# A change to a kernel

A Trainium2 kernel in raw Bass. Each change is traced through the code before it is run; then its result is given, and at the end why.

## The inputs

From the reference program:

~~~python
D_MODEL = 1024
BATCH = 1
SEQ = 256
DEPTH = 2
GRID_W = 64
N_HEADS = 16
N_KV_HEADS = 4
HEAD_DIM = D_MODEL // N_HEADS
GROUP = N_HEADS // N_KV_HEADS
Q_BLOCK = 128
ROPE_THETA = 10000.0
ATTN_QKV = N_HEADS * HEAD_DIM + 2 * N_KV_HEADS * HEAD_DIM
GLA_HEADS = 4
GLA_DK = D_MODEL // 2 // GLA_HEADS
GLA_DV = D_MODEL // GLA_HEADS
GLA_QK = GLA_HEADS * GLA_DK
GLA_V = GLA_HEADS * GLA_DV
GATE_RANK = 16
GATE_TAU = 16.0
GLA_CHUNK = 64
GLA_IN = 2 * GLA_QK + 2 * GLA_V + 2 * GATE_RANK
D_FF = 4 * D_MODEL
N_MIXERS = 2
N_ATTN = (DEPTH + 1) // 2
N_GLA = DEPTH // 2
EPS = 1e-6
N_ATTN_HEADS = 8
ATTN_HEAD_DIM = 64
ATTN_WIDTH = N_ATTN_HEADS * ATTN_HEAD_DIM
MOBA_BLOCK = 256
MOBA_TOPK = 3
Q_CHUNK = 16
CONV_WIDTH = 512
CONV_K = 3
N_BRANCH = 2
SPLIT_SIZES = (ATTN_WIDTH, ATTN_WIDTH, ATTN_WIDTH, CONV_WIDTH, CONV_WIDTH, CONV_WIDTH, D_MODEL, D_MODEL)
IN_COLS = sum(SPLIT_SIZES)
SPLIT_POINTS = tuple(int(s) for s in np.cumsum(SPLIT_SIZES)[:-1])
PEER_HEADS = 8
def setup_inputs(seed=0):
    out = dict(first_inputs(seed))
    for name, value in second_inputs(seed + 1).items():
        if name != "x":
            out[name + "_2"] = value
    return out
def setup_inputs(seed=0):
    import zlib
    import numpy as np
    out = dict(_drawn_inputs(seed))
    spreads = {}
    factors = {'attn_q_norm': 3.731, 'attn_k_norm': 3.43, 'norm2_g_2': 2.878, 'final_g_2': 2.91}
    for name, (base, spread) in spreads.items():
        noise = np.random.default_rng([zlib.crc32(name.encode()), seed]).standard_normal(out[name].shape)
        drawn = base * np.exp(spread * noise) if base else spread * noise
        out[name] = __import__('jax').numpy.asarray(drawn.astype(out[name].dtype))
    for name, factor in factors.items():
        out[name] = (out[name] * factor).astype(out[name].dtype)
    return out
~~~

## The kernel

This version passes the check below. Parts that the changes do not touch are left out, as marked.

~~~python
import math
from contextlib import ExitStack, contextmanager
import numpy as np
import concourse.bass as bass
from concourse import mybir
ALU = mybir.AluOpType
ACT = mybir.ActivationFunctionType
AX = mybir.AxisListType
F32 = mybir.dt.float32
F32R = mybir.dt.float32r
U32 = mybir.dt.uint32
P = 128
D = 1024
S = 256
T = S // P
KC = D // P
HALF = 512
EPS = 1e-6
SLOTS = 4
# ... lines 20 to 31 left out
PH, NKEYS, DKEY, TOPK = 8, 128, 128, 16
# ... lines 33 to 59 left out
class Stage:
    def __init__(self, nc, K, mem, name):
        K.stages += 1
        self.nc, self.K, self.mem, self.name, self.used = nc, K, mem, f"{name}{K.stages}", 0
    def sb(self, name, shape, dt=F32):
        return self.mem.enter_context(self.nc.sbuf_tensor(f"{self.name}_{name}", shape, dt))
    def ps(self, name, shape, dt=F32):
        return self.mem.enter_context(self.nc.psum_tensor(f"{self.name}_{name}", shape, dt))
    def sem(self, name):
        self.used += 1
        return self.mem.enter_context(self.nc.semaphore(f"{self.name}_{name}", num=STAGE_SEMS + self.used - 1))
    def pool_sem(self, name):
        self.K.pool_sems += 1
        return self.mem.enter_context(self.nc.semaphore(f"{self.name}_{name}",
# ... lines 74 to 79 left out
        st = Stage(nc, K, mem, name)
# ... lines 81 to 84 left out
def ring_view(K, slot, k=KC):
    return K.ring[:, slot, :].rearrange("p (k n) -> p k n", k=k)
def begin_ring(nc, K):
    K.loaded = K.used = 0
    nc.all_engine_barrier(sems_to_clear=range(K.ring_in[0].num, K.ada_out.num + 1))
def start_panels(dma, K, panels, split_done=None, first=None):
    for src, k in panels:
        before = K.loaded - SLOTS
# ... lines 93 to 98 left out
def take_panels(K, n):
    first = K.used
    K.used += n
    return range(first, first + n)
# ... lines 103 to 113 left out
def setup(nc, K, A, first_panels):
    with stage(nc, K, "setup") as st:
        rows = st.sb("rows", [KC, P])
        cols = st.ps("cols", [P, HALF])
        loaded, made, turned, gpsimd_own = map(st.sem, ("loaded", "made", "turned", "gpsimd_own"))
# ... lines 119 to 147 left out
        self.K, self.csum, self.source, self.layer, self.sum = K, csum, bias, layer, total
# ... lines 149 to 156 left out
    def tensor(self, pe, steps=range(12)):
# ... lines 158 to 172 left out
def norm(nc, K, gain=None, hT=None, out=None, panels=(), there=None):
    with stage(nc, K, "norm") as st:
        xn = st.sb("xn", [P, T, D])
        plain = gain is not None or there is not None
        rows = st.sb("rows", [P, D]) if gain is not None else there if there is not None else K.mod[:, 0, :]
# ... lines 178 to 180 left out
        squared, ms_done, std_done, scaled, xn_done, turned, hi_done, loaded, stored, dve_own = map(
# ... lines 182 to 239 left out
def between_blocks(nc, K, A, memory, csum):
    hT, rows = memory.hT, memory.shared[:, 0, :]
    with stage(nc, K, "bridge") as st:
        xn = st.sb("xn", [P, T, D])
# ... lines 244 to 247 left out
        (squared, ms_done, std_done, x_done, scaled, xn_done, turned, hi_done, dve_own) = map(
            st.sem, ("squared", "ms_done", "std_done", "x_done", "scaled", "xn_done", "turned", "hi_done", "dve_own"))
# ... lines 250 to 326 left out
def mlp(nc, K, hT, w_in, w_out, conditions, following=(), rows=(), scale=None):
    PAIRS = D_FF // HALF
# ... lines 329 to 331 left out
    panels = take_panels(K, 2 * PAIRS)
# ... lines 333 to 335 left out
    K.loaded = panels[0] + 2 * PAIRS
# ... lines 337 to 339 left out
    with stage(nc, K, "mlp") as st:
# ... lines 341 to 361 left out
        with nc.Block() as block:
# ... lines 363 to 391 left out
            def _(pe):
# ... lines 393 to 397 left out
                with pe.Fori(0, TURNS) as i:
                    def first(c):
# ... lines 400 to 423 left out
            def _(act):
                with act.Fori(0, TURNS) as i:
                    def first(c):
# ... lines 427 to 455 left out
            def _(dve):
                own = Chain(dve, dve_own)
                with dve.Fori(0, TURNS) as i:
                    def first(c):
# ... lines 460 to 473 left out
                    def condition(step):
                        half, k = step // STEPS, step % STEPS
                        slot = half % 2
# ... lines 477 to 512 left out
        self.K, self.sums, self.bank, self.xn, self.squares, self.rows, self.hT = K, sums, bank, xn, squares, rows, hT
# ... lines 514 to 569 left out
        def add(t, n):
            dve.wait_ge(self.summed, 2 * t + n + 1)
            x = self.K.x[:, t, n * HALF:(n + 1) * HALF]
            dve.tensor_tensor(x, x, self.sums[:, n, t, :], ALU.add).then_inc(self.added, 1)
# ... lines 574 to 605 left out
def gla(nc, K, A, memory, csum, gain, own_panels, out_panels, following):
    KINDS = ("k", "q", "v", "v", "gate", "gate")
    PANELS = len(KINDS)
# ... lines 609 to 611 left out
    hT, shared, keysT = memory.hT, memory.shared, memory.keysT
    panels = take_panels(K, PANELS + 2)
    z0 = 2 * GLA_H * GLA_DK + 2 * GLA_H * GLA_DV
    steps = [(r, t) for r in range(2) for t in range(T)]
    order = ((0, 1, 2), (3, 2, 1))
    with stage(nc, K, "gla") as st:
# ... lines 618 to 630 left out
        with ExitStack() as early:
            def first(name, shape):
                return early.enter_context(nc.sbuf_tensor(f"{st.name}_{name}", shape, F32))
# ... lines 634 to 676 left out
        with nc.Block(no_gpsimd_drain=True) as block:
# ... lines 678 to 979 left out
            def _(dve):
# ... lines 981 to 1043 left out
                def normalise(half):
                    for t in range(T):
                        for h in (2 * half, 2 * half + 1):
                            ins = dve.scalar_tensor_tensor(out=o[:, t, h, :], in0=o[:, t, h, :],
                                                           scalar=rstd[:, h, t:t + 1],
                                                           in1=gate[:, t, h * GLA_DV:(h + 1) * GLA_DV], op0=ALU.mult,
                                                           op1=ALU.mult)
                        ins.then_inc(ready, 1)
# ... lines 1052 to 1086 left out
def attention(nc, K, A, memory, gain, own_panels, out_panels, following):
    PANELS, PIECES_IN, ALL, BUFFERS = 3, 12, 20, 4
    PAIRS = N_HEADS // 2
    GROUPS = ((0, 8), (1, N_KV), (0, 8))
    hT, shared, keysT = memory.hT, memory.shared, memory.keysT
    panels = take_panels(K, PANELS + 2)
    scale = HD ** -0.5
    with stage(nc, K, "attn") as st:
        w = Parts(st.mem, nc, st.name, [P, BUFFERS, PIECE])
        side = Tables(st, K)
        rows = st.sb("rows", [P, D])
# ... lines 1098 to 1119 left out
        (scored, shift_done, exp_done, normed, turned, moved, pv_done, o_hi, o_moved, dve_own) = map(
            st.sem, ("scored", "shift_done", "exp_done", "normed", "turned", "moved", "pv_done", "o_hi", "o_moved",
                     "dve_own"))
# ... lines 1123 to 1146 left out
        with nc.Block(no_gpsimd_drain=True) as block:
# ... lines 1148 to 1162 left out
            def _(pe):
# ... lines 1164 to 1175 left out
                def score(pair):
                    if pair == 0:
                        pe.wait_ge(taken, 2)
                        pe.wait_ge(v_moved, T)
                    if pair in (0, 1):
                        pe.wait_ge(moved_in, 2 * T)
                    else:
                        pe.wait_ge(exp_done, 4 * (pair - 1))
                    if pair == 4:
                        pe.wait_ge(moved_in, 3 * T)
                    for t in range(T):
                        for h in (2 * pair, 2 * pair + 1):
                            mm = pe.matmul(score_of(h)[:, t, :], head(qT, h, h // 2)[:, t * P:(t + 1) * P],
                                           head(kT, h, h // 4), start=True, stop=True)
                    mm.then_inc(scored, 1)
# ... lines 1191 to 1254 left out
            def _(act):
# ... lines 1256 to 1270 left out
                def take_values():
                    for t in range(T):
                        act.activation(v[:, t, :], sums[:, 1, t, N_KV * HD:2 * N_KV * HD],
                                       ACT.Copy).then_inc(v_moved, 1)
# ... lines 1275 to 1278 left out
                def move_in(g):
                    for t in range(T):
                        act.wait_ge(turned_in, T * g + t + 1)
                        to = kT[:] if g == 1 else qT[:, 2 * g:2 * g + 4, :]
                        act.activation(to[:, :, t * P:(t + 1) * P],
                                       turned_bank(g, t).rearrange("p (k n) -> p k n", k=4),
                                       ACT.Copy).then_inc(moved_in, 1)
# ... lines 1286 to 1295 left out
                def move(pair):
# ... lines 1297 to 1299 left out
                    act.activation(probsT[:, slots_of(pair), :, :].rearrange("p h t n -> p h (t n)"), more[:, 2:4, :],
                                   ACT.Copy).then_inc(moved, 1)
                def high(pair):
                    act.wait_ge(pv_done, pair + 1)
                    act.activation(hT.hi[:, pair, :], o_of(pair), ACT.Copy).then_inc(o_hi, 1)
# ... lines 1305 to 1337 left out
            def _(dve):
# ... lines 1339 to 1401 left out
                def maximum(pair):
                    dve.wait_ge(scored, pair + 1)
# ... lines 1404 to 1407 left out
                def normalise(pair):
                    dve.wait_ge(exp_done, 4 * (pair + 1))
                    c = slice(4 * pair, 4 * pair + 4)
                    own(dve.reciprocal(inverse[:, c], total[:, c]))
                    a = probs[:, slots_of(pair), :, :].rearrange("p h t n -> p (h t) n")
                    dve.tensor_tensor(a, a, inverse[:, c].unsqueeze(2).to_broadcast([P, 4, S]),
                                      ALU.mult).then_inc(normed, 1)
# ... lines 1415 to 1444 left out
def block_one(nc, K, A, memory):
# ... lines 1446 to 1448 left out
    def wide(w, panels):
        return [(columns(w, n), KC) for n in panels]
    def pairs(layer, numbers):
        w_in, w_out = A.mlp_w_in[layer], A.mlp_w_out[layer]
# ... lines 1453 to 1461 left out
    norm(nc, K, gain(0, 0), hT=hT, panels=wide(w_qkv, (0, 2)))
    attention(nc, K, A, memory, gain(1, 0), own_panels=wide(w_qkv, (1,)),
              out_panels=wide(w_o, range(2)), following=pairs(0, range(2)))
    with nc.sbuf_tensor("csum0", [P, ADA], F32) as csum:
        mlp(nc, K, hT, A.mlp_w_in[0], A.mlp_w_out[0], conditions(0, csum), following=wide(w_gla, (1, 0, 2, 3)),
            rows=[(memory.shared[:, 0, :], gain(0, 1).partition_broadcast(P))])
        norm(nc, K, hT=hT, there=memory.shared[:, 0, :])
        gla(nc, K, A, memory, csum, gain(1, 1), own_panels=wide(w_gla, (4, 5)),
            out_panels=wide(A.gla_w_o[0], range(2)), following=pairs(1, range(2)))
    with nc.sbuf_tensor("csum1", [P, ADA], F32) as csum:
        mlp(nc, K, hT, A.mlp_w_in[1], A.mlp_w_out[1], conditions(1, csum), following=wide(A.w_in_2[0], range(SLOTS)),
            rows=[(memory.shared[:, 0, :], A.final_norm.rearrange("(a n) -> a n", a=1).partition_broadcast(P)),
# ... lines 1474 to 1480 left out
        self.K = K
# ... lines 1482 to 1485 left out
        own = Chain(pool, self.own_sem)
# ... lines 1487 to 1489 left out
        own(pool.affine_select(out=far[:], in_=far[:], compare_op=ALU.is_ge, fill=MASKED, base=0,
                               pattern=[[P, T], [-1, S]], channel_multiplier=1))
        own(pool.iota(self.few[:], pattern=[[1, TOPK]], base=0, channel_multiplier=0))
        own(pool.tensor_copy(self.K.places[:], self.few[:]))
def mix(nc, K, A, l, hT, shared, keysT, own_panels, following):
    kinds = ["q", "k", "v", "b", "c", "h", 0, 1, 2, 3]
    PANELS = len(kinds)
    panels = take_panels(K, PANELS + 2)
# ... lines 1498 to 1502 left out
    with stage(nc, K, "mix") as st:
# ... lines 1504 to 1519 left out
        scores = st.ps("scores", [P, 2, HALF])
# ... lines 1521 to 1526 left out
        (scored, bias_done, shift_done, exp_done, normed, turned_probs, moved, pv_done, o_hi, o_moved, merged, gated,
         back, dve_own) = map(
            st.sem, ("scored", "bias_done", "shift_done", "exp_done", "normed", "turned_probs", "moved", "pv_done",
# ... lines 1530 to 1537 left out
        with nc.Block(no_gpsimd_drain=True) as block:
            @block.sync
            def _(sp):
                sp.dma_start(conv_rows[:], conv_w).then_inc(small_in, 16)
                sp.dma_start(K.mod[:, 0, :], A.norm2_g_2[l:l + 1, :].partition_broadcast(P)).then_inc(K.mod_in, 16)
                sp.wait_ge(K.ada_out, 16 * (l + 1))
                sp.dma_start(K.mod[:, 1, :], row_of(K, l, SHIFT2)).then_inc(K.mod_in, 16)
# ... lines 1545 to 1567 left out
            def _(pe):
                def score_pair(h):
# ... lines 1570 to 1574 left out
                    for t in range(T):
                        for a in (h, h + 1):
                            mm = pe.matmul(score_of(a)[:, t, :], head("q", a)[:, t * P:(t + 1) * P], head("k", a),
                                           start=True, stop=True)
                            if t == T - 1:
                                mm.then_inc(scored, 1)
# ... lines 1581 to 1609 left out
                for slot in range(4 * PANELS):
# ... lines 1611 to 1613 left out
                    pe.wait_ge(split_done, slot + 1)
# ... lines 1615 to 1630 left out
                    if slot == 0:
                        pe.wait_ge(small_in, 16)
                        pe.transpose(scores[:, 0, 0:12], conv_rows[:], K.ident[0:12, 0:12]).then_inc(cols_done, 1)
# ... lines 1634 to 1670 left out
            def _(act):
                def split(p):
                    i, c = panels[p // 4], p % 4
                    if c == 0:
                        act.wait_ge(K.ring_in[i % SLOTS], arrived(i))
                    if p >= BUFFERS:
                        act.wait_ge(piece_used, p - BUFFERS + 1)
                    act.activation(w.hi[:, p % BUFFERS, :], K.ring[:, i % SLOTS, c * PIECE:(c + 1) * PIECE],
                                   ACT.Copy).then_inc(hi_done, 1)
# ... lines 1680 to 1701 left out
                def move(h):
# ... lines 1703 to 1705 left out
                    act.activation(probsT[:, h % 2, :, :], turn, ACT.Copy).then_inc(moved, 1)
                def hi_of(pair):
                    act.wait_ge(pv_done, 2 * pair + 2)
                    act.activation(ya.hi[:, pair, :], o, ACT.Copy).then_inc(o_hi, 1)
                def move_keys(n):
                    act.wait_ge(keys_turned, n + 1)
                    act.activation(keysT[:, 4 * n:4 * n + 4, :],
                                   scores[:, n % 2, :].rearrange("p (m n) -> p m n", m=4),
                                   ACT.Copy).then_inc(keys_moved, 1)
                for p in range(4 * PANELS + 8):
                    split(p)
                    if p == 3:
                        act.wait_ge(cols_done, 1)
                        act.activation(conv_cols[:].rearrange("p k c -> p (k c)"), scores[:, 0, 0:12],
                                       ACT.Copy).then_inc(cols_moved, 1)
# ... lines 1721 to 1733 left out
                    if p == 4 * PANELS + 3:
                        act.wait_ge(conv_done, 1)
                        act.activation(yc.hi, turned["c"][:], ACT.Copy).then_inc(conv_hi, 1)
# ... lines 1737 to 1740 left out
            def _(dve):
# ... lines 1742 to 1747 left out
                def maximum(h):
                    dve.wait_ge(scored, h + 1)
# ... lines 1750 to 1757 left out
                def normalise(h):
                    dve.wait_ge(exp_done, T * (h + 1))
                    c = slice(T * h, T * h + T)
                    own(dve.reciprocal(inverse[:, c], total[:, c]))
                    a = probs[:, h % 2, :, :]
                    dve.tensor_tensor(a, a, inverse[:, c].unsqueeze(2).to_broadcast([P, T, S]),
                                      ALU.mult).then_inc(normed, 1)
# ... lines 1765 to 1793 left out
def experts(nc, K, A, l, shared, keysT, following=()):
    VS = 8
    UNITS = T * PH
    LAST = UNITS - 1
# ... lines 1798 to 1806 stand in the diff
        xn = st.sb("xn", [P, T, D])
# ... lines 1808 to 1814 stand in the diff
        place_f = st.sb("place_f", [P, 2, 2, TOPK])
        sums, left = (st.sb(n, [P, 2, TOPK * TOPK]) for n in ("sums", "left"))
        best_at = st.sb("best_at", [P, 2, TOPK], U32)
        half = st.sb("half", [P, 2, 2, TOPK], U32)
        half_f = st.sb("half_f", [P, 2, 2, TOPK])
        hot = st.sb("hot", [P, 4 * TOPK, TOPK])
# ... lines 1821 to 1825 left out
        ssq, base, std, rstd = (st.sb(n, [P, 2 * T]) for n in ("ssq", "base", "std", "rstd"))
        diagonal = [st.sb(f"diagonal{n}", [P, TOPK, P]) for n in range(2)]
        factor1, scale2 = v_slot[:, 6, :], v_slot[:, 7, :]
        factor2, scaled = xn[:, 0, :], xn[:, 1, :]
        scale1 = scores[:, 0, 0:4, :].rearrange("p h n -> p (h n)")
        spare = hot[:].rearrange("p a b -> p (a b)")[:, 0:HALF]
        first = st.ps("first", [P, 2, HALF])
        second = st.ps("second", [P, 2, HALF])
        third = st.ps("third", [P, 2, HALF])
        fourth = st.ps("fourth", [P, 2, HALF])
# ... lines 1836 to 1848 stand in the diff
        (factor_in, mod_in, res_done, x_done, sq_done, base_done, std_done, scaled_x, xn_done, turned, act_moved,
         dve_moved, h2_there) = map(
            st.sem, ("factor_in", "mod_in", "res_done", "x_done", "sq_done", "base_done", "std_done", "scaled_x",
                     "xn_done", "turned", "act_moved", "dve_moved", "h2_there"))
        (q_done, q_moved, scored, scores_moved, at_ready, shift_done, e_done, dots_done, gelu_done, weight_done,
         diagonal_ready, v_used, v_by_dve, factor2_in, next_in, act_own, dve_own) = map(
            st.sem, ("q_done", "q_moved", "scored", "scores_moved", "at_ready", "shift_done", "e_done", "dots_done",
                     "gelu_done", "weight_done", "diagonal_ready", "v_used", "v_by_dve", "factor2_in", "next_in",
                     "act_own", "dve_own"))
        def u_row(n, j):
            if j < 4:
# ... lines 1860 to 1868 stand in the diff
        def v_arrived(n, j):
            return 16 * (n * TOPK // VS + j // VS + 1)
        with nc.Block() as block:
            @block.sync
            def _(sp):
                sp.wait_ge(K.ada_out, 16 * (l + 1))
# ... lines 1875 to 1883 stand in the diff
                                 ).then_inc(next_in, 16)
                    sp.dma_start(K.mod[:, 1, :], row_of(K, l + 1, SHIFT1)).then_inc(next_in, 16)
                    sp.wait_ge(at_ready, UNITS)
                    sp.dma_start(scale1, row_of(K, l + 1, SCALE1)).then_inc(next_in, 16)
                    sp.wait_ge(dots_done, UNITS * TOPK)
                    sp.wait_ge(v_in[TOPK % VS - 1], v_arrived(LAST, TOPK - 1))
                    start_panels(sp, K, following)
            @block.gpsimd
            def _(pool):
                def gather_u(n, j):
                    pool.indirect_dma_start(
                        u_row(n, j), None, rows_u,
                        bass.IndirectOffsetOnAxis(ap=at[:, n, j:j + 1], axis=0)).then_inc(u_in[j], 16)
                def gather_v(n, j):
                    pool.indirect_dma_start(
# ... lines 1899 to 1935 stand in the diff
                    for j in range(TOPK):
                        if n == LAST and j - VS in BY_DVE:
                            pool.wait_ge(v_by_dve, BY_DVE.index(j - VS) + 1)
                        else:
                            before = j + 1 - VS
                            if n == LAST and before > 0:
                                before = by_pe(before)
# ... lines 1943 to 1948 stand in the diff
            def _(dve):
                own = Chain(dve, dve_own)
                def add(t, n):
                    dve.wait_ge(res_done, 2 * t + n + 1)
# ... lines 1953 to 1964 stand in the diff
                    for f in (0, HALF):
                        dve.scalar_tensor_tensor(
                            out=xn[:, t, f:f + HALF], in0=K.x[:, t, f:f + HALF], scalar=rstd[:, t:t + 1],
                            in1=K.mod[:, 0, f:f + HALF], op0=ALU.mult, op1=ALU.mult).then_inc(scaled_x, 1)
                    for f in (0, HALF):
                        dve.wait_ge(scaled_x, 1 + 2 * t + f // HALF + 1)
                        dve.tensor_tensor(xn[:, t, f:f + HALF], xn[:, t, f:f + HALF], K.mod[:, 1, f:f + HALF],
                                          ALU.add).then_inc(xn_done, 1)
                    dve.wait_ge(turned, 2 * t + 2)
                    dve.tensor_copy(halves(h2T, 2 * t + 1),
                                    turn[t][:, 1, :].rearrange("p (k n) -> p k n", k=4)).then_inc(dve_moved, 1)
                def sixteen(*lists):
                    own.several(*(dve.max(v[:, 0:8], source) for v, _, source, _ in lists))
                    own.several(*(ins for v, place, source, spare in lists
                                  for ins in (dve.max_index(place[:, 0:8], v[:, 0:8], source),
                                              dve.match_replace(spare, v[:, 0:8], source, GONE))))
# ... lines 1981 to 1990 stand in the diff
                    own.several(dve.tensor_copy(place_f[:, 0:many], place[:, 0:many]),
                                *(dve.tensor_tensor(sums[:, i].rearrange("p (a b) -> p a b", b=TOPK),
# ... lines 1993 to 1998 stand in the diff
                                      ALU.mult).then_inc(shift_done, many)
                    own.several(dve.tensor_scalar(half[:, 0:many, 0, :], best_at[:, 0:many], 4, None,
                                                  ALU.logical_shift_right),
                                dve.tensor_scalar(half[:, 0:many, 1, :], best_at[:, 0:many], 15, None,
                                                  ALU.bitwise_and))
                    own(dve.tensor_copy(half_f[:, 0:many], half[:, 0:many]))
                    cells = hot[:, 0:2 * many * TOPK, :]
                    wanted = half_f[:, 0:many].rearrange("p i a k -> p (i a k)")
                    own(dve.tensor_tensor(cells, wanted.unsqueeze(2).to_broadcast([P, 2 * many * TOPK, TOPK]),
                                          K.places[:].unsqueeze(1).to_broadcast([P, 2 * many * TOPK, TOPK]),
                                          ALU.is_equal))
                    table = place_f[:, 0:many].rearrange("p i a k -> p (i a) k")
                    cells4 = cells.rearrange("p (g k) j -> p g k j", k=TOPK)
                    own(dve.tensor_tensor(cells4, cells4,
                                          table.unsqueeze(2).to_broadcast([P, 2 * many, TOPK, TOPK]), ALU.mult))
                    own(dve.tensor_reduce(key[:, 0:many].rearrange("p i a k -> p (i a k)"), cells, AX.X, ALU.add))
                    own(dve.scalar_tensor_tensor(out=expert_f[:, 0:many], in0=key[:, 0:many, 0, :],
                                                 scalar=float(NKEYS), in1=key[:, 0:many, 1, :], op0=ALU.mult,
                                                 op1=ALU.add))
# ... lines 2018 to 2023 stand in the diff
                                                 ALU.add, dots[:, n, j:j + 1]).then_inc(dots_done, 1)
                    dve.wait_ge(e_done, n + 1)
# ... lines 2026 to 2033 left out
                dve.wait_ge(mod_in, 16)
                dve.scalar_tensor_tensor(out=K.mod[:, 0, :], in0=scale2, scalar=1.0, in1=K.mod[:, 0, :],
# ... lines 2036 to 2051 stand in the diff
                    if n == PH + 2:
                        dve.wait_ge(v_used, TOPK * PH)
                        dve.wait_ge(factor2_in, 16)
# ... lines 2055 to 2057 left out
                dve.wait_ge(dots_done, UNITS * TOPK)
                dve.wait_ge(weight_done, UNITS)
                if following:
# ... lines 2061 to 2075 left out
                give_x(1, also)
            @block.scalar
            def _(act):
                own = Chain(act, act_own)
                def square(t, n):
                    act.wait_ge(x_done, 2 * t + n + 1)
                    own(act.activation(spare, K.x[:, t, n * HALF:(n + 1) * HALF], ACT.Square,
                                       accum_out=ssq[:, 2 * t + n:2 * t + n + 1]))
                    act.sem_inc(sq_done, 1)
                def spread(t):
                    act.wait_ge(base_done, t + 1)
                    act.activation(std[:, t:t + 1], ssq[:, 2 * t + 1:2 * t + 2], ACT.Sqrt, scale=1.0 / D,
                                   bias=base[:, t:t + 1]).then_inc(std_done, 1)
                def take_turned(t):
                    act.wait_ge(turned, 2 * t + 1)
                    act.activation(halves(h2T, 2 * t), turn[t][:, 0, :].rearrange("p (k n) -> p k n", k=4),
                                   ACT.Copy).then_inc(act_moved, 1)
                def copy_h2(t):
                    act.wait_ge(act_moved, t + 1)
# ... lines 2095 to 2117 stand in the diff
                                   accum_out=total[:, n:n + 1]).then_inc(e_done, 1)
                def weights(n):
                    act.wait_ge(dots_done, TOPK * n + TOPK)
# ... lines 2121 to 2134 left out
                move_queries(0)
                move_queries(1)
                move_scores(0)
                move_scores(1)
                copy_h2(0)
                move_queries(2)
# ... lines 2141 to 2178 stand in the diff
                    gates(n + 1)
                    weights(n - 1)
                    weights(n)
                weights(LAST)
            @block.tensor
            def _(pe):
                def residual(t, n, some):
                    if t == 0 and some.start == 0:
                        i = out_panels[n]
                        pe.wait_ge(K.ring_in[i % SLOTS], arrived(i))
                    for k in some:
                        mm = pe.matmul(made[t][:, n, :], yT[:, k, t * P:(t + 1) * P],
                                       ring_view(K, out_panels[n] % SLOTS)[:, k, :], start=k == 0, stop=k == KC - 1)
                    if some.stop == KC:
                        mm.then_inc(res_done, 1)
                def transposes(t, n):
                    pe.wait_ge(xn_done, 2 * t + n + 1)
                    for k in range(4):
                        f = (4 * n + k) * P
                        mm = pe.transpose(turn[t][:, n, k * P:(k + 1) * P], xn[:, t, f:f + P], K.ident[:])
                    mm.then_inc(turned, 1)
                def project_step(s):
# ... lines 2201 to 2213 stand in the diff
                def score(s):
                    c, t = steps[s]
# ... lines 2216 to 2225 stand in the diff
                        if n == LAST and j in BY_DVE:
                            continue
                        pe.wait_ge(diagonal_ready, TOPK * n + (by_pe(j + 1) if n == LAST else j + 1))
                        pe.wait_ge(v_in[j % VS], v_arrived(n, j))
                        for b in range(2):
                            mm = pe.matmul(y[n // PH][:, b, :], diagonal[n % 2][:, j, :],
                                           v_slot[:, j % VS, b * HALF:(b + 1) * HALF],
                                           start=n % PH == 0 and j == 0, stop=False, skip_group_check=True)
                        mm.then_inc(v_used, 1)
                residual(0, 0, range(0, KC))
                residual(0, 1, range(0, KC))
                residual(1, 0, range(0, 5))
                transposes(0, 0)
                residual(1, 0, range(5, 6))
                transposes(0, 1)
                residual(1, 0, range(6, 7))
                project_step(0)
# ... lines 2243 to 2270 stand in the diff
                    score(s)
                    rows(n, range(8, 12))
# ... lines 2273 to 2279 stand in the diff
class Layer:
    def __init__(self, nc, l):
        self.outer, self.inner = ExitStack(), ExitStack()
        self.keysT = self.outer.enter_context(nc.sbuf_tensor(f"keysT{l}", [P, 2 * PH, P], F32))
        self.shared = self.outer.enter_context(nc.sbuf_tensor(f"shared{l}", [P, 2, D], F32))
        self.hT = Parts(self.inner, nc, f"mix{l}_hT", [P, KC, S])
def block_two(nc, K, A, memory):
    def wide(w, panels):
        return [(columns(w, n), KC) for n in panels]
    for l in range(LAYERS):
        w_in, w_out, w_query = (w[l] for w in (A.w_in_2, A.w_out_2, A.w_query_2))
        proj = [w[l].rearrange("(k p) n -> p k n", p=P) for w in (A.w_attn_proj_2, A.w_conv_proj_2)]
        memory = memory or Layer(nc, l)
        keysT, hT = memory.keysT, memory.hT
        with memory.inner:
# ... lines 2295 to 2301 stand in the diff
        memory = None
def program(nc, A, out):
    K = Kept()
    K.stages = K.pool_sems = 0
    K.ada_dram = nc.dram_tensor("ada_rows", (LAYERS, 6, D), F32, kind="Internal").ap()
    with ExitStack() as kept:
        def sb(name, shape, dt=F32):
            return kept.enter_context(nc.sbuf_tensor(name, shape, dt))
        K.ring = sb("ring", [P, SLOTS, PANEL])
        K.x = sb("x", [P, T, D])
        K.mod = sb("mod", [P, 2, D])
        K.ident = sb("ident", [P, P])
        K.pick = sb("pick", [P, 6, 6])
        K.c_cols = sb("c_cols", [P, KC])
        K.far = sb("far", [P, T, S])
        K.places = sb("places", [P, TOPK])
        K.ring_in = [kept.enter_context(nc.semaphore(f"ring_in{n}")) for n in range(SLOTS)]
        K.keys_in = kept.enter_context(nc.semaphore("keys_in"))
        K.mod_in = kept.enter_context(nc.semaphore("mod_in"))
        K.ada_out = kept.enter_context(nc.semaphore("ada_out"))
        K.rows_in = kept.enter_context(nc.semaphore("rows_in"))
# ... lines 2323 to 2338 left out
def kernel(**inputs):
# ... lines 2340 to 2344 left out
    A = Kept()
# ... lines 2346 to 2356 left out
~~~

## The check

Each version is built for the chip and then run in the instruction-level simulator with its race detector on. The run must end, and the outputs must be finite and agree with the reference within bounds. A version can fail by a data race, a semaphore race, a deadlock, NaN or inf, wrong values, a read of memory that it has not written, or a refusal by the build. The simulator fills memory that was never written with NaN and refuses most reads of bytes that still belong to an earlier tile.

## Change 1, to the kernel above

~~~diff
--- before.py
+++ after.py
@@ -1798,9 +1798,12 @@
     rows_u = A.expert_u_2.rearrange("l e d -> (l e) d")
     rows_v = A.expert_v_2.rearrange("l e d -> (l e) d")
     BY_DVE = range(1, TOPK, 2)
-    out_panels, panels = take_panels(K, 2), take_panels(K, SLOTS)
+    early_panels, out_panels, late_panels = take_panels(K, 2), take_panels(K, 2), take_panels(K, 2)
+    panels = [*early_panels, *late_panels]
     queries = [(A.w_query_2[l][:, n * HALF:(n + 1) * HALF].rearrange("(k p) n -> p k n", p=P), KC) for n in (2, 3)]
-    steps = [(c, t) for t in range(T) for c in range(4)] + [(c, None) for c in range(4, 2 * PH)]
+    steps = [(c, t) for t in range(T) for c in range(PH)] + [(c, None) for c in range(PH, 2 * PH)]
+    EARLY = T * PH
+    BORROWED = 4
     with stage(nc, K, "experts") as st:
         yT = shared[:].rearrange("p r n -> p (r n)").rearrange("p (k n) -> p k n", k=KC)
         u_first = st.sb("u_first", [P, 2, D])
@@ -1808,7 +1811,7 @@
         h2T = st.sb("h2T", [P, KC, S])
         scores = st.sb("scores", [P, T, PH, 2 * NKEYS])
         v_slot = st.sb("v_slot", [P, VS, D])
-        q = st.sb("q", [P, 2, S])
+        q = st.sb("q", [P, 2 * S])
         rest = st.sb("rest", [P, 2, 2 * NKEYS])
         value = st.sb("value", [P, 2, 2, TOPK])
         place = st.sb("place", [P, 2, 2, TOPK], U32)
@@ -1836,13 +1839,15 @@
         made = (first, second)
         turn = (third, second)
         h2_ps = [a[:].rearrange("p b n -> p (b n)") for a in turn]
-        EARLY = 14
-        def apart(s):
-            return first if s < EARLY and s % 2 else fourth
+        def lane(s):
+            n, lanes = (S, 2) if steps[s][1] is None else (P, 4)
+            return slice(s % lanes * n, s % lanes * n + n)
         def ahead(s):
-            return max(s - 2 if s <= EARLY else s - 1, -1) + 1
+            return s - 1 if s >= EARLY else max(s - 3, 0)
         def cut(t):
             return slice(0, S) if t is None else slice(t * P, (t + 1) * P)
+        def scores_for(n):
+            return {0: 2, 1: 4, 2: 8, 4: EARLY + 4}.get(n, len(steps))
         y = (first, fourth)
         u_in = [st.pool_sem(f"u_in{j}") for j in range(TOPK)]
         v_in = [st.pool_sem(f"v_in{j}") for j in range(VS)]
@@ -1860,9 +1865,9 @@
                 return (u_first, shared)[j // 2][:, j % 2, :]
             if n == 0 and j < 8:
                 return diagonal[j // 2 - 2][:, j % 2 * KC:(j % 2 + 1) * KC, :].rearrange("p a b -> p (a b)")
-            if n == 0 and j >= 12:
-                return (xn, K.mod)[j // 2 - 6][:, j % 2, :]
-            slot = panels[0 if n == 0 else j // 4 - 1] % SLOTS
+            if n < BORROWED and j < 8:
+                return (xn, K.mod)[j // 2 - 2][:, j % 2, :]
+            slot = (panels[2], *out_panels)[j // 4 - 1] % SLOTS
             return K.ring[:, slot, j % 4 * D:(j % 4 + 1) * D]
         def by_pe(rows):
             return rows - len([j for j in BY_DVE if j < rows])
@@ -1875,9 +1880,9 @@
                 sp.dma_start(factor1, row_of(K, l, GATE1)).then_inc(factor_in, 16)
                 sp.dma_start(scale2, row_of(K, l, SCALE2)).then_inc(mod_in, 16)
                 for n in range(2):
-                    sp.wait_ge(res_done, 3 + n)
+                    sp.wait_ge(q_done, 12 + 4 * n)
                     start_panels(sp, K, queries[n:n + 1])
-                sp.wait_ge(dots_done, TOPK)
+                sp.wait_ge(dots_done, BORROWED * TOPK)
                 sp.dma_start(factor2, row_of(K, l, GATE2)).then_inc(factor2_in, 16)
                 if following:
                     sp.dma_start(K.mod[:, 0, :], A.norm1_g_2[l + 1:l + 2, :].partition_broadcast(P)
@@ -1899,37 +1904,29 @@
                         v_slot[:, j % VS, :], None, rows_v,
                         bass.IndirectOffsetOnAxis(ap=at[:, n, j:j + 1], axis=0)).then_inc(v_in[j % VS], 16)
                 pool.wait_ge(at_ready, 1)
+                for j in (0, 1, 4, 5, 6, 7):
+                    gather_u(0, j)
+                pool.wait_ge(res_done, 3)
+                for j in range(8, 12):
+                    gather_u(0, j)
                 pool.wait_ge(res_done, 2 * T)
-                for j in range(8):
+                for j in (2, 3, 12, 13, 14, 15):
                     gather_u(0, j)
                 for j in range(6):
                     gather_v(0, j)
-                pool.wait_ge(h2_there, T)
-                pool.wait_ge(xn_done, 2 * T)
-                for j in range(12, TOPK):
-                    gather_u(0, j)
-                pool.wait_ge(q_done, 8)
-                for j in range(8, 12):
-                    gather_u(0, j)
+                pool.wait_ge(x_done, 2 * T)
                 for j in range(6, VS):
                     gather_v(0, j)
                 pool.wait_ge(at_ready, 2)
-                for j in range(4):
+                for j in range(TOPK):
+                    if j == 4:
+                        pool.wait_ge(h2_there, T)
+                        pool.wait_ge(xn_done, 2 * T)
                     pool.wait_ge(dots_done, j + 1)
-                    gather_u(1, j)
-                pool.wait_ge(q_done, 12)
-                for j in range(8, 12):
-                    pool.wait_ge(dots_done, j + 1)
-                    gather_u(1, j)
-                for j in range(4, 8):
-                    pool.wait_ge(dots_done, j + 4 + 1)
                     gather_u(1, j)
                 for j in range(VS, TOPK):
                     pool.wait_ge(v_used, j - VS + 1)
                     gather_v(0, j)
-                pool.wait_ge(q_done, 16)
-                for j in range(12, TOPK):
-                    gather_u(1, j)
                 for n in range(1, UNITS):
                     if n < LAST:
                         pool.wait_ge(at_ready, n + 2)
@@ -1943,6 +1940,8 @@
                             pool.wait_ge(v_used, TOPK * n + before)
                         gather_v(n, j)
                         if n < LAST:
+                            if n + 1 == BORROWED and j == 4:
+                                pool.wait_ge(q_done, EARLY + 4)
                             pool.wait_ge(dots_done, TOPK * n + j + 1)
                             gather_u(n + 1, j)
             @block.vector
@@ -1953,12 +1952,11 @@
                     f = slice(n * HALF, (n + 1) * HALF)
                     own(dve.tensor_tensor(xn[:, t, f], made[t][:, n, :], factor1[:, f], ALU.mult))
                     dve.tensor_tensor(K.x[:, t, f], K.x[:, t, f], xn[:, t, f], ALU.add).then_inc(x_done, 1)
-                def normalise(t):
-                    add(t, 0)
+                def first_half(t):
                     dve.wait_ge(sq_done, 2 * t + 1)
                     dve.tensor_scalar(base[:, t:t + 1], ssq[:, 2 * t:2 * t + 1], 1.0 / D, EPS, ALU.mult,
                                       ALU.add).then_inc(base_done, 1)
-                    add(t, 1)
+                def normalise(t):
                     dve.wait_ge(std_done, t + 1)
                     own(dve.reciprocal(rstd[:, t:t + 1], std[:, t:t + 1]))
                     dve.wait_ge(x_done, 2 * t + 2)
@@ -1981,10 +1979,11 @@
                     own.several(*(dve.max(v[:, 8:16], spare) for v, _, _, spare in lists))
                     own.several(*(dve.max_index(place[:, 8:16], v[:, 8:16], spare)
                                   for v, place, _, spare in lists))
-                def choose(n, both=True):
+                def best_keys(n, both=True):
                     many = 2 if both else 1
                     units = range(n, n + many)
                     square = [P, TOPK, TOPK]
+                    dve.wait_ge(scores_moved, scores_for(n))
                     sixteen(*((value[:, i, a, :], place[:, i, a, :],
                                scores[:, u // PH, u % PH, a * NKEYS:(a + 1) * NKEYS],
                                rest[:, i, a * NKEYS:(a + 1) * NKEYS]) for i, u in enumerate(units) for a in range(2)))
@@ -1993,6 +1992,9 @@
                                                     value[:, i, 0, :].unsqueeze(2).to_broadcast(square),
                                                     value[:, i, 1, :].unsqueeze(1).to_broadcast(square), ALU.add)
                                   for i in range(many)))
+                def choose(n, both=True):
+                    many = 2 if both else 1
+                    units = range(n, n + many)
                     sixteen(*((best[:, u, :], best_at[:, i, :], sums[:, i], left[:, i])
                               for i, u in enumerate(units)))
                     dve.tensor_scalar(shift[:, n:n + many], best[:, n:n + many, 0], -1.0, None,
@@ -2018,6 +2020,8 @@
                     dve.tensor_scalar(at[:, n:n + many, :], expert_f[:, 0:many], float(l * EXPERTS), None,
                                       ALU.add).then_inc(at_ready, many)
                 def unit(n):
+                    if n % PH == 0:
+                        dve.wait_ge(h2_there, n // PH + 1)
                     for j in range(TOPK):
                         dve.wait_ge(u_in[j], 16 * n + 16)
                         dve.tensor_tensor_reduce(u_row(n, j), u_row(n, j), h2_ps[n // PH], 1.0, 0.0, ALU.mult,
@@ -2036,16 +2040,21 @@
                                          op0=ALU.add, op1=ALU.mult).then_inc(scaled_x, 1)
                 dve.wait_ge(scaled_x, 1)
                 dve.wait_ge(factor_in, 16)
+                add(0, 0)
+                first_half(0)
+                add(0, 1)
                 normalise(0)
-                dve.wait_ge(scores_moved, 2)
+                best_keys(0, both=False)
                 choose(0, both=False)
+                add(1, 0)
+                best_keys(1, both=False)
+                first_half(1)
+                add(1, 1)
+                choose(1, both=False)
                 normalise(1)
-                dve.wait_ge(scores_moved, 4)
-                choose(1, both=False)
-                dve.wait_ge(h2_there, T)
                 unit(0)
                 for n in range(2, UNITS, 2):
-                    dve.wait_ge(scores_moved, min(2 * n + 8, len(steps)))
+                    best_keys(n)
                     choose(n)
                     unit(n - 1)
                     unit(n)
@@ -2095,23 +2104,21 @@
                     act.wait_ge(dve_moved, t + 1)
                     act.activation(h2_ps[t], xn[:, t, :], ACT.Copy).then_inc(h2_there, 1)
                 def move_queries(s):
-                    c, t = steps[s]
                     act.wait_ge(q_done, s + 1)
-                    if s >= 2:
-                        act.wait_ge(scored, s - 1)
-                    act.activation(q[:, s % 2, cut(t)], apart(s)[:, 0, cut(t)],
-                                   ACT.Copy).then_inc(q_moved, 1)
+                    if ahead(s):
+                        act.wait_ge(scored, ahead(s))
+                    act.activation(q[:, lane(s)], fourth[:, 0, lane(s)], ACT.Copy).then_inc(q_moved, 1)
                 def move_scores(s):
                     c, t = steps[s]
                     act.wait_ge(scored, s + 1)
                     a = c % 2 * NKEYS
                     if t is None:
                         act.activation(scores[:, :, c // 2, a:a + NKEYS],
-                                       apart(s)[:, 1, 0:S].rearrange("p (t n) -> p t n", t=T),
+                                       fourth[:, 1, lane(s)].rearrange("p (t n) -> p t n", t=T),
                                        ACT.Copy).then_inc(scores_moved, 1)
                     else:
-                        act.activation(scores[:, t, c // 2, a:a + NKEYS],
-                                       apart(s)[:, 1, cut(t)], ACT.Copy).then_inc(scores_moved, 1)
+                        act.activation(scores[:, t, c // 2, a:a + NKEYS], fourth[:, 1, lane(s)],
+                                       ACT.Copy).then_inc(scores_moved, 1)
                 def gates(n):
                     act.wait_ge(shift_done, n + 1)
                     act.activation(e[:, n, :], best[:, n, :], ACT.Exp, bias=shift[:, n:n + 1],
@@ -2141,38 +2148,43 @@
                 move_queries(3)
                 move_scores(2)
                 move_scores(3)
+                move_queries(4)
+                for s in range(5, PH):
+                    move_queries(s)
+                    move_scores(s - 1)
+                move_scores(PH - 1)
                 square(1, 0)
                 square(1, 1)
                 spread(1)
                 take_turned(1)
                 gates(0)
                 copy_h2(1)
-                move_queries(4)
-                for s in range(5, 12):
+                move_queries(PH)
+                for s in range(PH + 1, EARLY):
                     move_queries(s)
                     move_scores(s - 1)
+                move_scores(EARLY - 1)
                 gates(1)
-                for s in (12, 13):
-                    move_queries(s)
-                    move_scores(s - 1)
-                move_scores(13)
                 weights(0)
-                for s in (14, 15):
+                for s in (16, 17):
                     move_queries(s)
                     move_scores(s)
                 gates(2)
                 gates(3)
                 weights(1)
-                for s in (16, 17):
+                for s in (18, 19):
                     move_queries(s)
                     move_scores(s)
                 weights(2)
-                for s in (18, 19):
+                for s in (20, 21):
                     move_queries(s)
                     move_scores(s)
                 gates(4)
                 gates(5)
                 weights(3)
+                for s in (22, 23):
+                    move_queries(s)
+                    move_scores(s)
                 weights(4)
                 for n in range(6, UNITS, 2):
                     gates(n)
@@ -2201,13 +2213,13 @@
                     c, t = steps[s]
                     if c % 4 == 0:
                         pe.wait_ge(K.ring_in[panels[c // 4] % SLOTS], arrived(panels[c // 4]))
-                    if c == 0 and t is not None:
+                    if c == 0:
                         pe.wait_ge(act_moved, t + 1)
                         pe.wait_ge(dve_moved, t + 1)
                     if ahead(s):
                         pe.wait_ge(q_moved, ahead(s))
                     for k in range(KC):
-                        mm = pe.matmul(apart(s)[:, 0, cut(t)],
+                        mm = pe.matmul(fourth[:, 0, lane(s)],
                                        chunk_of(K, panels[c // 4], c % 4)[:, k, :], h2T[:, k, cut(t)],
                                        start=k == 0, stop=k == KC - 1)
                     mm.then_inc(q_done, 1)
@@ -2216,10 +2228,8 @@
                     pe.wait_ge(q_moved, s + 1)
                     if ahead(s):
                         pe.wait_ge(scores_moved, ahead(s))
-                    for half_of in range(T) if t is None else (t,):
-                        f = half_of * P
-                        mm = pe.matmul(apart(s)[:, 1, f:f + P], q[:, s % 2, f:f + P], keysT[:, c, :],
-                                       start=True, stop=True)
+                    for f in range(lane(s).start, lane(s).stop, P):
+                        mm = pe.matmul(fourth[:, 1, f:f + P], q[:, f:f + P], keysT[:, c, :], start=True, stop=True)
                     mm.then_inc(scored, 1)
                 def rows(n, some):
                     for j in some:
@@ -2243,28 +2253,26 @@
                 project_step(1)
                 score(0)
                 score(1)
-                residual(1, 0, range(7, KC))
-                residual(1, 1, range(0, KC))
                 project_step(2)
                 project_step(3)
                 score(2)
                 score(3)
+                residual(1, 0, range(7, KC))
+                residual(1, 1, range(0, KC))
+                project_step(4)
+                for s in range(5, PH):
+                    project_step(s)
+                    score(s - 1)
+                score(PH - 1)
                 transposes(1, 0)
                 transposes(1, 1)
-                project_step(4)
-                for s in range(5, EARLY):
+                project_step(PH)
+                for s in range(PH + 1, EARLY):
                     project_step(s)
                     score(s - 1)
                 score(EARLY - 1)
-                pe.wait_ge(scores_moved, EARLY)
-                rows(0, range(0, 4))
-                project_step(14)
-                rows(0, range(4, 8))
-                score(14)
-                project_step(15)
-                rows(0, range(8, TOPK))
-                score(15)
-                for n, s in ((1, 16), (2, 18)):
+                for n in range(4):
+                    s = EARLY + 2 * n
                     rows(n, range(0, 4))
                     project_step(s)
                     rows(n, range(4, 8))
@@ -2273,7 +2281,6 @@
                     project_step(s + 1)
                     rows(n, range(12, TOPK))
                     score(s + 1)
-                rows(3, range(0, TOPK))
                 pe.wait_ge(scores_moved, len(steps))
                 for n in range(4, UNITS):
                     rows(n, range(TOPK))
@@ -2295,7 +2302,7 @@
             if l:
                 norm(nc, K, hT=hT, panels=wide(w_in, range(2, SLOTS)))
             mix(nc, K, A, l, hT, memory.shared, keysT, own_panels=wide(w_in, range(SLOTS, 10)),
-                following=[(w, 4) for w in proj] + wide(w_out, range(2)) + wide(w_query, range(2)))
+                following=[(w, 4) for w in proj] + wide(w_query, range(2)) + wide(w_out, range(2)))
         with memory.outer:
             experts(nc, K, A, l, memory.shared, keysT,
                     following=wide(A.w_in_2[l + 1], range(2)) if l + 1 < LAYERS else ())
~~~

### Trace

1. Hunks in order.
 - Panels become early (2), out (2), late (2). `steps` becomes 8 columns per t, then 8 whole ones (24 in all). `EARLY` = 16, `BORROWED` = 4.
 - `q` becomes `[P, 2 * S]`, the same bytes.
 - `apart` gives way to `lane`. All queries go in `fourth` bank 0 and all scores in bank 1. `ahead` changes and `scores_for` is new.
 - `u_row`: rows 4..7 of units 1..3 go to `xn` and `K.mod`; later rows use ring slots.
 - sync: new waits on `q_done` and `dots_done`.
 - gpsimd: gathers are reordered and waits are replaced.
 - vector: `normalise` is split into `first_half` and `normalise`, `choose` into `best_keys` and `choose`, and the opening order is new.
 - scalar and tensor: new step order. block_two: query panels load before out panels.

2. Ring. Let the early panels be b, b+1, out b+2, b+3, late b+4, b+5. The late ones reuse the slots of b, b+1. Is a late load too early? Panel b serves c 0..3, which is s 0..3 and 8..11, so `q_done` 12 ends its use. Panel b+1 serves s 4..7 and 12..15, ended by `q_done` 16. `sp.wait_ge(q_done, 12 + 4 * n)` gives exactly 12 and 16. mix's `following` was reordered to match: query panels, then out panels. All are KC deep.

3. Gathers of unit 0. Rows 8..11 go in the slot of `out_panels[0]`, last read by `residual(1, 0)`, whose increment is `res_done` 3; the wait is 3. Rows 12..15 and rows 2, 3 (`shared`, which is yT) wait for 4. Rows 4..7 lie in `diagonal`, not yet in use. `v_slot` 6 and 7 hold `factor1` and `scale2`; `x_done` 4 follows the last `factor1` read, and the `scale2` read precedes `dve.wait_ge(scaled_x, 1)`. Closed.

4. Gathers of units 1..3. Rows 4, 5 in `xn` and 6, 7 in `K.mod` wait for `h2_there` 2 and `xn_done` 4. `copy_h2(1)` is the last reader of `xn`, and it waits for `act_moved` and `dve_moved`, which follow the transposes. The next writer of both buffers is sync, after `dots_done` 64, which is units 0..3 complete. Unit 4 rows 4..7 use panel b+4's slot, read by s 16..19; the wait is `q_done` 20. Closed.

5. `best_keys(0)` needs scores 0 and 1 of t=0: `scores_for(0)` = 2. For n=1 it is 4, for n=2 it is 8 (units 2 and 3 use c 4..7), for n=4 it is 20 (c 8..11 are s 16..19), then 24. Correct. `best_keys(1)` overwrites `value`, `place_f` and `sums` after `choose(0)`, whose readers of them go through `own`. Closed.

6. What scratch do ACT and DVE share in the new opening? `spare = hot[:].rearrange("p a b -> p (a b)")[:, 0:HALF]` is the first 512 of the 1024 elements of `hot`. ACT writes it in `own(act.activation(spare, K.x[...], ACT.Square, ...))`. DVE `choose` writes and reads `cells = hot[:, 0:2 * many * TOPK, :]`; with `many` = 1 that is 32 × 16 = 512 elements, the identical bytes.

7. Old order: `choose(0)`, then `normalise(1)`, which issued both adds and waited `std_done` 2, then `choose(1)`. `spread(1)` follows both squares of t=1 on ACT, so both squares had ended before `choose(1)`.

8. New order: `add(1, 0)`, `best_keys(1)`, `first_half(1)`, `add(1, 1)`, `choose(1)`, `normalise(1)`.
 - `square(1, 0)` waits `x_done` 3, after `choose(0)`. `first_half(1)` waits `sq_done` 3, so that square ends before `choose(1)`. Closed for it.
 - `square(1, 1)` waits `x_done` 4, incremented by `add(1, 1)`. The next DVE code is `choose(1)`.
 - Does anything in `choose(1)` wait for `sq_done` 4 or `std_done` 2? Its body is `sixteen`, `shift`, `half`, `half_f`, `cells`, `key`, `expert_f`, `at`, and its own chain counts `dve_own` only. The `std_done` 2 wait sits in `normalise(1)`, which comes after it.
 - So ACT's write of `spare` and DVE's `is_equal` write, multiply and reduce on the same 512 elements are unordered. If the square lands inside that span, `key` is wrong as well. The architecture page of the Trainium skill says the engines are independent and that unsynchronised access to the same memory is a hazard. Nothing closes this one: it is a data race.

9. PSUM banks. `project_step(s)` writes `fourth[:, 0, lane(s)]` and, for s < 16, its own `q_moved` wait is for no more than max(s-3, 0). For s = 1 there is no wait at all, so PE may write lane 1 of bank 0 while ACT's `move_queries(0)` reads lane 0 of that bank. For s = 17 the wait is 16, but `score(16)`, issued before it, waits for `q_moved` 17, so move 16 is done. `first` and `fourth` alternated before; now all lanes share bank 0, and scores share bank 1 the same way. The PSUM page says a TensorE write and a ScalarE read in one bank and quadrant collide even on disjoint columns. Do the lanes themselves stay safe? Yes: among the early steps lane s is reused at s+4 (wait s+1), and among the whole steps, which have two lanes, at s+2 (wait s+1), so the bytes are ordered. The bank is not.

10. Accumulation in that bank: each project runs its eight k to the end before the next `start`, so bit clearing harms nothing finished. At s = 16, `ahead` gives 15, so moves 0..14 are done, covering lanes 0 and 1 (moves 12 and 13). At s = 17, 16 moves are done, covering lanes 2 and 3. Fine.

11. Deadlock: PE's `rows(0)` needs `weights(0)`, which ACT issues after `gates(1)`; `shift_done` 2 comes from `choose(1)`, which needs only 4 scores and `add(1, 1)`. `residual(1, 1)` stands after `score(3)`, and ACT's moves 0..3 precede nothing it needs. `move_queries(4..7)` come before `square(1, 0)`; their PE steps' own waits are only for the early panels and for ACT's query and score moves. No cycle was found.

12. Ranking. Step 8 holds on every schedule as a pair of unordered accesses, since no printed wait joins `square(1, 1)` to `choose(1)`. Step 9 is a bank conflict of the same class and is met even earlier. Wrong values could follow, but a detector would report the race first. The forecast is a data race.

Verdict before the run: it fails with a data race (chance of passing: 5 in 100).

### Result

The version failed with a data race.

~~~text
PsumBankConflict: PSUM bank conflict (core 0): Activation READ(experts10_fourth) and the earlier PE WRITE(experts10_fourth) both use PSUM bank 6, partitions 0-31, and nothing orders them: the earlier instruction is PE instruction #4325 and engine Activation is only synchronized with PE instructions through #4317.
Prior Instruction I-9544 :  PE Matmult out=[dt.float32@experts10_fourth_set+128:[[1024, 128], [1, 128]]] in=[dt.float32@experts10_h2T_set+1792:[[2048, 128], [1, 128]], dt.float32@ring_set+7808:[[16384, 128], [1, 128]]] start_tensor_calc=False stop_tensor_calc=True tile_size=(128, 128) tile_position=(0, 0)  update:S[experts10_q_done]++1
Current Instruction I-9014 : ACT Activation wait:S[experts10_q_done]>=1 out=[dt.float32@experts10_q_set:[[512, 128], [1, 128]]] in=[dt.float32@experts10_fourth_set:[[1024, 128], [1, 128]], 0, 1, 0] func=ActivationFunctionType.Copy  update:S[experts10_q_moved]++1
~~~

## Trying a fix

Step 9 found it: PE write #4325 is `project_step(1)` in `experts10_fourth` columns 128 up, with no `q_moved` wait; the ACT read waiting `q_done` 1 is `move_queries(0)`, synchronized only through PE #4317. `ahead` must cover the previous move. Step 8's `spare` overlap is mended too.

~~~diff
--- before.py
+++ after.py
@@ -1844,5 +1844,5 @@
             return slice(s % lanes * n, s % lanes * n + n)
         def ahead(s):
-            return s - 1 if s >= EARLY else max(s - 3, 0)
+            return s
         def cut(t):
             return slice(0, S) if t is None else slice(t * P, (t + 1) * P)
@@ -2051,4 +2051,5 @@
                 first_half(1)
                 add(1, 1)
+                dve.wait_ge(sq_done, 2 * T)
                 choose(1, both=False)
                 normalise(1)
~~~

Every projection now waits for all earlier query moves and every score for all earlier score moves, so both banks of `fourth` have one user at a time. `move_queries(s)` waits for score s-1, which PE issues after `project_step(s)` at the latest, so no cycle appears. The `sq_done` 4 wait needs only `x_done` 4, already issued by `add(1, 1)`. The main risk is another fault hidden behind the first, in the reordered gathers or left-out lines. Chance of passing: 82 in 100.

The patched version passed the check.

The run confirms that the two edits together pass the simulator; the patched version was not run on a chip. Neither edit ran alone, so the `sq_done` wait is not proven by itself. The bank fault is cured, but every `move_queries(s)` after the first now also waits for score s - 1, which bank 0 and the lanes of `q` do not need. The look-ahead of the lanes is given up. "needs only `x_done` 4" is false: ACT reaches `square(1, 1)` after `move_scores(PH - 1)`.

## Why change 1 failed

The deciding rule comes from the report and the PSUM page: two engines in one bank and quadrant collide even at disjoint columns. That page reports errors and wrong reads on trn2, so on a chip the read could return wrong data if the accesses overlap. Before the change, neighbouring early steps used different banks, and `ahead` made PE wait until the last user of a bank had been read out.

The trace in hindsight. The forecast was right. Step 9 decided it: "For s = 1 there is no wait at all" is the reported pair. One clause of step 11 is false: `choose(1)` does not need "only 4 scores and `add(1, 1)`". `first_half(1)` stands before it and waits for `sq_done` 3, which comes from `square(1, 0)`, and ACT reaches that only after `move_scores(PH - 1)`, so 8 scores must be done. The step's conclusion stands, since the PE steps up to `score(PH - 1)` wait for nothing that `choose(1)` makes. Step 8 named a second race, on `spare`. The first run stopped earlier, so no run reported it. The printed code supports it, and the patched version orders the two sides by waiting for `sq_done` 4 before `choose(1)`. That version keeps the panels, gathers and step order of the change, so its pass leaves the trace's ring, gather, score-wait and deadlock checks (steps 2 to 5 and 11) unopposed in the simulator.

To carry over. When a change packs outputs of successive matmul steps into column lanes of one PSUM bank, check that each read by another engine in that bank and quadrant is ordered against every write there, before it or after it, because disjoint columns do not separate the engines.
